# A change to a kernel

A Trainium2 kernel in Tile. Each change is traced through the code before it is run; then its result is given, and at the end why.

## The inputs

From the reference program:

~~~python
D_MODEL = 1024
BATCH = 1
SEQ = 1024
DEPTH = 1
HEAD_DIM = 64
ATTN_WIDTH = D_MODEL // 2
N_ATTN_HEADS = ATTN_WIDTH // HEAD_DIM
REC_WIDTH = D_MODEL - ATTN_WIDTH
REC_BLOCKS = 8
REC_BLOCK = REC_WIDTH // REC_BLOCKS
MIX_WIDTH = ATTN_WIDTH + REC_WIDTH
IN_WIDTH = 3 * ATTN_WIDTH + 2 * REC_WIDTH
REC_CONV = 4
LRU_C = 8.0
D_FF = 3 * D_MODEL
FFN_CONV = 3
WINDOW_DILATIONS = ((128, 1), (512, 4), (2048, 16))
BLOCK = 128
ROPE_THETA = 10000.0
EPS = 1e-6
NEG_INF = -1e30
kernel_name = "hybrid_dilated_attn_rglru_convffn"
_first_inputs = setup_inputs
_narrow_inputs = setup_inputs
~~~

The reference program's inputs, by name, type and shape:

~~~text
x: float32 [1, 1024, 1024]
positions: int32 [1, 1024]
g_mix: float32 [1, 1024]
w_in: float32 [1, 1024, 2560]
q_norm_g: float32 [1, 64]
k_norm_g: float32 [1, 64]
rec_conv_w: float32 [1, 4, 512]
rec_conv_b: float32 [1, 512]
w_rg: float32 [1, 8, 64, 64]
b_rg: float32 [1, 8, 64]
w_ig: float32 [1, 8, 64, 64]
b_ig: float32 [1, 8, 64]
lru_lambda: float32 [1, 512]
g_attn_out: float32 [1, 512]
g_rec_out: float32 [1, 512]
w_out: float32 [1, 1024, 1024]
g_ffn: float32 [1, 1024]
w_up: float32 [1, 1024, 6144]
ffn_conv_w: float32 [1, 3, 6144]
ffn_conv_b: float32 [1, 6144]
w_down: float32 [1, 3072, 1024]
~~~

## The kernel

This version passes the check below.

~~~python
from contextlib import ExitStack
import concourse.bass as bass
import concourse.tile as tile
from concourse import mybir
from concourse._compat import with_exitstack
F32 = mybir.dt.float32
F32R = mybir.dt.float32r
I32 = mybir.dt.int32
AF = mybir.ActivationFunctionType
OP = mybir.AluOpType
AX = mybir.AxisListType
PSUM = bass.MemoryType.PSUM
P = 128
S = 1024
D = 1024
NK = D // P
NT = S // P
H = 8
HD = 64
W = 512
DFF = 3072
NF = DFF // P
EPS = 1e-6
MAGIC = 12582912.0
INV2PI = 0.15915494309189535
PI2_1 = 6.28125
PI2_2 = 0.0019350051879882812
PI2_3 = 3.019916050561733e-07
PI = 3.1415925
E1 = 2.718281828459045
V_GMIX, V_GFFN, V_GATT, V_GREC = 0, 8, 16, 20
V_RCW, V_RCB, V_BRG, V_BIG, V_LAM = 24, 40, 44, 48, 52
V_FCW, V_FCB = 56, 200
NVEC = 248
NW2 = 9
NRAW = 3
C_MASK, C_MID, C_ID, C_ONE, C_SEL, C_BLK, C_FREQ = 0, 512, 640, 768, 896, 1024, 1028
NCST = 1060
@with_exitstack
def layer_kernel(ctx, tc, xT, xP, pos, vec, qkg, cst, w_in, w_rg, w_ig, w_out, w_up, w_down, out):
    nc = tc.nc
    V, A, G, T = nc.vector, nc.scalar, nc.gpsimd, nc.tensor
    def pool(name, side="left", space=bass.MemoryType.SB):
        st = ctx.enter_context(ExitStack())
        p = st.enter_context(tc.tile_pool(name=name, bufs=1, space=space, side=side, reuse_waits="tile"))
        return p, st
    cp, _ = pool("cp")
    sp, _ = pool("sp")
    pw, _ = pool("pw")
    py, _ = pool("py")
    dr = ctx.enter_context(tc.tile_pool(name="dr", bufs=1, space=bass.MemoryType.DRAM))
    pr, pr_close = pool("pr", "right")
    pa, pa_close = pool("pa", "right")
    pk, pk_close = pool("pk")
    ps, ps_close = pool("psA", space=PSUM)
    cur = [ps]
    nmm = [3]
    def big(p, tag, bufs, dt=F32):
        return p.tile([P, S], dt, name=tag, tag=tag, bufs=bufs)
    nw2 = [0]
    attn = [False]
    def w2():
        nw2[0] += 1
        second = nw2[0] % NW2 >= NW2 - 2 and not attn[0]
        t = pw.tile([P, 2, W], F32R, name="w2", tag="w2b" if second else "w2", bufs=2 if second else NW2 - 2)
        return t[:, 0, :], t[:, 1, :]
    def stg():
        return pw.tile([P, 2, W], F32R, name="stg", tag="stg", bufs=2)
    def mm(name="mm"):
        return cur[0].tile([P, S], F32, name=name, tag="mm", bufs=nmm[0])
    def sm(name="sm"):
        return cur[0].tile([P, W], F32, name=name, tag="sm", bufs=2)
    def cols(n, name, bufs=2):
        return sp.tile([P, n], F32, name=name, tag=name, bufs=bufs)
    def load_piece(src):
        raw = pw.tile([P, W], F32, name="raw", tag="raw", bufs=NRAW)
        nc.sync.dma_start(out=raw, in_=src)
        return raw
    def split_piece(raw, get=None):
        hi, lo = get or w2()
        A.activation(hi, raw, AF.Copy)
        V.tensor_tensor(lo, raw, hi.bitcast(F32), op=OP.subtract)
        return hi, lo
    def mm3(dst, wh, wl, xh, xl, first, last):
        T.matmul(dst, wh, xh, start=first, stop=False)
        T.matmul(dst, wh, xl, start=False, stop=False)
        T.matmul(dst, wl, xh, start=False, stop=last)
    CH = [slice(0, 512), slice(512, 1024)]
    def blocked(x):
        return x.rearrange("p (q r i) -> p q r i", r=4, i=32)
    def natural(x):
        return x.rearrange("p (q i r) -> p q r i", r=4, i=32)
    vecs = cp.tile([P, NVEC], F32, name="vecs")
    consts = cp.tile([P, NCST], F32, name="consts")
    qkgs = cp.tile([P, 2 * HD], F32, name="qkgs")
    posi = cp.tile([P, NT], I32, name="posi")
    mask = consts[:, C_MASK:C_MASK + 4 * P]
    mmid = consts[:, C_MID:C_MID + P]
    sel = consts[:, C_SEL:C_SEL + P]
    blk = consts[:, C_BLK:C_BLK + 4]
    ident = consts[:, C_ID:C_ID + P]
    ones = consts[:, C_ONE:C_ONE + P]
    freq = consts[:, C_FREQ:C_FREQ + 32]
    def vc(base, i):
        return vecs[:, base + i:base + i + 1]
    mh = cp.tile([P, 1], F32, name="mh")
    V.memset(mh, -0.5)
    warm = cp.tile([P, 1], F32, name="warm")
    A.activation(warm, mh, AF.Tanh)
    nc.sync.dma_start(out=vecs, in_=vec)
    def win_src(k, g):
        return w_in[k * P:(k + 1) * P, g * W:(g + 1) * W]
    xraw, wraw = [], []
    def load_x(k):
        x = big(pa, "xr", 4) if k < 4 else big(pr, "cv", 5)
        src = xP[k * P:(k + 1) * P, :]
        if k == 0:
            nc.sync.dma_start(out=x[:, CH[0]], in_=src[:, CH[0]])
            wraw.append(load_piece(win_src(k, 3)))
            nc.sync.dma_start(out=x[:, CH[1]], in_=src[:, CH[1]])
        else:
            nc.sync.dma_start(out=x, in_=src)
            wraw.append(load_piece(win_src(k, 3)))
        xraw.append(x)
    for k in range(4):
        load_x(k)
    nc.sync.dma_start(out=consts, in_=cst)
    nc.sync.dma_start(out=qkgs, in_=qkg)
    nc.sync.dma_start(out=posi, in_=pos)
    def rstd_cols(src, n, scale, name, bufs=2):
        ms = cols(n, name + "_m", bufs)
        V.tensor_scalar(ms, src, scale, EPS, op0=OP.mult, op1=OP.add)
        r = cols(n, name, bufs)
        G.tensor_tensor(r, ms, mh.to_broadcast([P, n]), op=OP.pow)
        return r
    def stat_cols(s2, p=None):
        p = sm("stat") if p is None else p
        for t in range(NT):
            T.matmul(p[:, t:t + 1], s2[:, t * P:(t + 1) * P], ones[:, 0:1], start=True, stop=True)
        return p
    def dg_tile():
        return cp.tile([P, W], F32, name="dg", tag="dg", bufs=2)
    def rows_of(r, dst, get=None):
        for c in range(2):
            dg = dg_tile()
            V.tensor_tensor(dg.rearrange("p (t j) -> p t j", j=P), ident.unsqueeze(1).to_broadcast([P, 4, P]),
                            r[:, c * 4:(c + 1) * 4].unsqueeze(2).to_broadcast([P, 4, P]), op=OP.mult)
            p = (get or sm)("rows")
            T.matmul(p, ones, dg, start=True, stop=True)
            A.activation(dst[:, CH[c]], p, AF.Copy)
    s2 = big(pa, "ga", 4)
    xh = [pk.tile([P, S], F32R, name=f"xh{k}") for k in range(NK)]
    xl = [pk.tile([P, S], F32R, name=f"xl{k}") for k in range(NK)]
    wxr, wgr = [], []
    xr01 = [mm("xr0"), mm("xr1")]
    for k in range(NK):
        x = xraw[k]
        cs = CH if k == 0 else [slice(0, S)]
        for i, c in enumerate(cs):
            A.activation(xh[k][:, c], x[:, c], AF.Copy, scale=vc(V_GMIX, k))
            if i == 0:
                wxr.append(split_piece(wraw[k]))
            V.scalar_tensor_tensor(xl[k][:, c], x[:, c], vc(V_GMIX, k), xh[k][:, c].bitcast(F32),
                                   op0=OP.mult, op1=OP.subtract)
        if k + 4 < NK:
            load_x(k + 4)
        for c in range(2):
            for f in range(2):
                mm3(xr01[f][:, CH[c]], wxr[k][0][:, f * P:(f + 1) * P], wxr[k][1][:, f * P:(f + 1) * P],
                    xh[k][:, CH[c]], xl[k][:, CH[c]], k == 0, k == NK - 1)
    for k in range(NK):
        if k == 0:
            A.activation(s2, xraw[k], AF.Square)
        else:
            sq = big(pa, "ga", 4)
            A.activation(sq, xraw[k], AF.Square)
            V.tensor_tensor(s2, s2, sq, op=OP.add)
    def proj_f(w, f, name):
        p = mm(name)
        for k in range(NK):
            for c in range(2):
                mm3(p[:, CH[c]], w[k][0][:, f * P:(f + 1) * P], w[k][1][:, f * P:(f + 1) * P],
                    xh[k][:, CH[c]], xl[k][:, CH[c]], k == 0, k == NK - 1)
        return p
    def rope_tables():
        n = NT * 32
        wk = big(pa, "ga", 4)
        ang, kf, r, c = (wk[:, i * n:(i + 1) * n] for i in range(4))
        posf = cols(NT, "posf", 1)
        V.tensor_copy(posf, posi)
        a3 = ang.rearrange("p (t j) -> p t j", j=32)
        V.tensor_tensor(a3, posf.unsqueeze(2).to_broadcast([P, NT, 32]),
                        freq.unsqueeze(1).to_broadcast([P, NT, 32]), op=OP.mult)
        V.tensor_scalar(kf, ang, INV2PI, MAGIC, op0=OP.mult, op1=OP.add)
        V.tensor_scalar(kf, kf, MAGIC, None, op0=OP.subtract)
        V.scalar_tensor_tensor(r, kf, -PI2_1, ang, op0=OP.mult, op1=OP.add)
        V.scalar_tensor_tensor(r, kf, -PI2_2, r, op0=OP.mult, op1=OP.add)
        V.scalar_tensor_tensor(r, kf, -PI2_3, r, op0=OP.mult, op1=OP.add)
        V.tensor_scalar(r, r, PI, -PI, op0=OP.min, op1=OP.max)
        V.scalar_tensor_tensor(c, r, -1.0, r, op0=OP.mult, op1=OP.max)
        V.tensor_scalar(c, c, -1.0, PI / 2, op0=OP.mult, op1=OP.add)
        A.activation(ang, r, AF.Sin)
        A.activation(kf, c, AF.Sin)
        sin3 = ang.rearrange("p (t j) -> p t j", j=32)
        cos3 = kf.rearrange("p (t j) -> p t j", j=32)
        gs = cols(4 * HD, "gs", 1)
        V.tensor_scalar(gs[:, 0:64], qkgs[:, 0:64], -0.125, None, op0=OP.mult)
        V.tensor_copy(gs[:, 64:128], qkgs[:, 64:128])
        V.tensor_scalar(gs[:, 128:256], gs[:, 0:128], -1.0, None, op0=OP.mult)
        tabs = []
        for i in range(2):
            t = big(pa, "ga", 4)
            ta = t[:, 0:512].rearrange("p (t j) -> p t j", j=HD)
            tb = t[:, 512:1024].rearrange("p (t j) -> p t j", j=HD)
            def gb(o):
                return gs[:, o:o + 32].unsqueeze(1).to_broadcast([P, NT, 32])
            V.tensor_tensor(ta[:, :, 0:32], cos3, gb(i * 64), op=OP.mult)
            V.tensor_tensor(ta[:, :, 32:64], cos3, gb(i * 64 + 32), op=OP.mult)
            V.tensor_tensor(tb[:, :, 0:32], sin3, gb(128 + i * 64 + 32), op=OP.mult)
            V.tensor_tensor(tb[:, :, 32:64], sin3, gb(i * 64), op=OP.mult)
            tabs.append((ta, tb))
        return tabs
    gws = []
    for i, wsrc in enumerate((w_rg, w_ig)):
        gw = pw.tile([P, 4, P], F32, name="raw", tag="raw", bufs=NRAW)
        V.memset(gw, 0.0)
        for par in range(2):
            nc.scalar.dma_start(out=gw[par * 64:(par + 1) * 64, :, par * 64:(par + 1) * 64],
                                in_=wsrc[par::2].rearrange("n c d -> c n d"))
        gh, gl_ = (x.rearrange("p (f c) -> p f c", c=P) for x in (lambda t: (t[:, 0, :], t[:, 1, :]))(stg()))
        A.activation(gh, gw, AF.Copy)
        V.tensor_tensor(gl_, gw, gh.bitcast(F32), op=OP.subtract)
        gws.append((gh, gl_))
    pstat = stat_cols(s2)
    rcol = rstd_cols(pstat[:, 0:NT], NT, 1.0 / D, "rcol", 1)
    xr_ps = [xr01[0], xr01[1], proj_f(wxr, 2, "xr2")]
    rB = big(pa, "ga", 4)
    rows_of(rcol, rB)
    lam = vecs[:, V_LAM:V_LAM + 4]
    spt = cols(4, "spt", 1)
    e1 = cols(4, "e1", 1)
    z = cols(4, "z", 1)
    z2 = cols(4, "z2", 1)
    base = cp.tile([P, 1], F32, name="base")
    V.memset(base, E1)
    V.scalar_tensor_tensor(z, lam, -1.0, lam, op0=OP.mult, op1=OP.min)
    G.tensor_tensor(e1, base.to_broadcast([P, 4]), z, op=OP.pow)
    V.tensor_scalar(z, e1, 2.0, None, op0=OP.add)
    V.reciprocal(z, z)
    V.tensor_tensor(z, z, e1, op=OP.mult)
    V.tensor_tensor(z2, z, z, op=OP.mult)
    V.tensor_scalar(spt, z2, 1.0 / 17, 1.0 / 15, op0=OP.mult, op1=OP.add)
    for q in (13, 11, 9, 7, 5, 3, 1):
        V.tensor_tensor(spt, spt, z2, op=OP.mult)
        V.tensor_scalar(spt, spt, 1.0 / q, None, op0=OP.add)
    V.tensor_tensor(spt, spt, z, op=OP.mult)
    V.tensor_scalar(z, lam, -1.0, 0.0, op0=OP.mult, op1=OP.max)
    V.scalar_tensor_tensor(spt, spt, 2.0, z, op0=OP.mult, op1=OP.add)
    V.tensor_scalar(spt, spt, 2.0, None, op0=OP.mult)
    hb = cols(8, "hb", 1)
    V.tensor_scalar(hb, vecs[:, V_BRG:V_BRG + 8], 0.5, None, op0=OP.mult)
    ns4 = cols(4, "ns4", 1)
    V.tensor_scalar(ns4, spt, -2.0, None, op0=OP.mult)
    xs = [None] * 4
    xc = [None] * 4
    gl = [None] * 4
    late = [None] * 4
    def rec_evac(f, p):
        xs[f] = big(pa, "xr", 4)
        if f == 0:
            y = big(pr, "cv", 5)
            A.activation(y, p, AF.Copy)
            p = y
        V.tensor_tensor(natural(xs[f]), blocked(p), blocked(rB), op=OP.mult)
    def rec_conv(f):
        x, y = xs[f], big(pr, "cv", 5)
        A.activation(y, x, AF.Identity, bias=vc(V_RCB, f), scale=vc(V_RCW, 3 * 4 + f))
        for j in (1, 2, 3):
            V.scalar_tensor_tensor(y[:, j:], x[:, 0:S - j], vc(V_RCW, (3 - j) * 4 + f), y[:, j:],
                                   op0=OP.mult, op1=OP.add)
        hi, lo = big(pr, "cv", 5, F32R), big(pr, "cv", 5, F32R)
        A.activation(hi, y, AF.Copy)
        V.tensor_tensor(lo, y, hi.bitcast(F32), op=OP.subtract)
        xc[f] = (y, hi, lo)
    def rec_gates(f):
        y, hi, lo = xc[f]
        th = []
        for i in range(2):
            p = mm("gate")
            for c in range(2):
                mm3(p[:, CH[c]], gws[i][0][:, f, :], gws[i][1][:, f, :], hi[:, CH[c]], lo[:, CH[c]], True, True)
            t = big(pr, "lt", 3)
            A.activation(t, p, AF.Tanh, bias=hb[:, i * 4 + f:i * 4 + f + 1], scale=0.5)
            th.append(t)
        t, ti = th
        e = big(pr, "lt", 3)
        A.activation(e, t, AF.Exp, bias=ns4[:, f:f + 1], scale=ns4[:, f:f + 1])
        A.activation(t, t, AF.Tanh, bias=spt[:, f:f + 1], scale=spt[:, f:f + 1])
        A.activation(e, e, AF.Copy, bias=0.5, scale=0.5)
        V.scalar_tensor_tensor(ti, ti, 1.0, y, op0=OP.add, op1=OP.mult)
        V.tensor_tensor(e, e, t, op=OP.mult)
        A.activation(t, e, AF.Copy, bias=1.0, scale=-2.0)
        V.scalar_tensor_tensor(e, e, 1.0, e, op0=OP.subtract, op1=OP.mult)
        late[f] = (t, ti, e)
    def rec_scan(f):
        t, ti, e = late[f]
        A.activation(e, e, AF.Sqrt, scale=-1.0)
        V.tensor_tensor(ti, ti, e, op=OP.mult)
        V.tensor_tensor_scan(e, t, ti, 0.0, op0=OP.mult, op1=OP.add)
        A.activation(gl[f], gl[f], AF.Gelu_apprx_tanh)
        V.tensor_tensor(gl[f], gl[f], e, op=OP.mult)
    def gr_evac(f, p):
        g = big(py, "gl", 4)
        V.tensor_tensor(natural(g), blocked(p), blocked(rB), op=OP.mult)
        gl[f] = g
    def rec_norm():
        s2r = big(pr, "cv", 5)
        A.activation(s2r, gl[0], AF.Square)
        for f in range(1, 4):
            sq = big(pr, "cv", 5)
            A.activation(sq, gl[f], AF.Square)
            V.tensor_tensor(s2r, s2r, sq, op=OP.add)
        pst = stat_cols(s2r)
        rr = rstd_cols(pst[:, 0:NT], NT, 1.0 / 512, "rrec", 1)
        rrB = big(pr, "cv", 5)
        rows_of(rr, rrB)
        for f in range(4):
            V.scalar_tensor_tensor(gl[f], gl[f], vc(V_GREC, f), rrB, op0=OP.mult, op1=OP.mult)
    def pieces(g):
        return [split_piece(load_piece(win_src(k, g))) for k in range(NK)]
    def proj_t(w, tp, name):
        p = mm(name)
        for k in range(NK):
            for j in range(2):
                ts = slice((2 * tp + j) * P, (2 * tp + j + 1) * P)
                o = p[:, CH[j]]
                T.matmul(o, xh[k][:, ts], w[k][0], start=k == 0, stop=False)
                T.matmul(o, xl[k][:, ts], w[k][0], start=False, stop=False)
                T.matmul(o, xh[k][:, ts], w[k][1], start=False, stop=k == NK - 1)
        return p
    def qk_norm_rope(p, tp, tab, last=False):
        y, sq = big(pa, "xr", 4), big(pa, "ga", 4)
        for j in range(2):
            A.activation(y[:, CH[j]], p[:, CH[j]], AF.Copy, scale=rcol[:, 2 * tp + j:2 * tp + j + 1])
        A.activation(sq, y, AF.Square)
        y3 = y.rearrange("p (h d) -> p h d", d=HD)
        ss = cols(16, "ss")
        V.tensor_reduce(out=ss, in_=sq.rearrange("p (h d) -> p h d", d=HD), axis=AX.X, op=OP.add)
        r = rstd_cols(ss, 16, 1.0 / HD, "qkr")
        V.tensor_tensor(y3, y3, r.unsqueeze(2).to_broadcast([P, 16, HD]), op=OP.mult)
        ta, tb = tab
        for j in range(2):
            t = 2 * tp + j
            yj = y3[:, j * H:(j + 1) * H, :]
            sj = sq.rearrange("p (h d) -> p h d", d=HD)[:, j * H:(j + 1) * H, :]
            for a, b in ((0, 32), (32, 0)):
                V.tensor_tensor(sj[:, :, a:a + 32], yj[:, :, b:b + 32],
                                tb[:, t:t + 1, a:a + 32].to_broadcast([P, H, 32]), op=OP.mult)
            V.tensor_tensor(yj, yj, ta[:, t:t + 1, :].to_broadcast([P, H, HD]), op=OP.mult)
        (V if last else G).tensor_tensor(y, y, sq, op=OP.add)
        return y
    stores = {n: [dr.tile([P, 2, S], F32R, name=f"{n}{f}") for f in range(4)] for n in "kq"}
    def to_feature(ys, half, name):
        for f in range(4):
            p = sm("tr")
            for j in range(4):
                T.transpose(p[:, j * P:(j + 1) * P], ys[j // 2][:, (j % 2) * W + f * P:(j % 2) * W + (f + 1) * P], ident)
            st = stg()
            A.activation(st[:, 0, :], p, AF.Copy)
            V.tensor_tensor(st[:, 1, :], p, st[:, 0, :].bitcast(F32), op=OP.subtract)
            nc.gpsimd.dma_start(out=stores[name][f][:, :, CH[half]], in_=st)
    vs = []
    def v_evac(p, t):
        v = big(pr, "cv" if t < 5 else "lt", 5 if t < 5 else 3, F32R).rearrange("p (h d) -> p h d", d=P)
        r = rcol[:, t:t + 1]
        pv_ = p.rearrange("p (h d) -> p h d", d=HD)
        A.activation(v[:, :, 0:HD], pv_, AF.Copy, scale=r)
        V.scalar_tensor_tensor(v[:, :, HD:P], pv_, r, v[:, :, 0:HD].bitcast(F32), op0=OP.mult, op1=OP.subtract)
        vs.append(v)
    wgr = pieces(4)
    for f in range(3):
        rec_evac(f, xr_ps[f])
    rec_conv(0)
    rec_evac(3, proj_f(wxr, 3, "xr3"))
    gr_evac(0, proj_f(wgr, 0, "gr"))
    rec_conv(1)
    rec_gates(0)
    tabs = rope_tables()
    gr_evac(1, proj_f(wgr, 1, "gr"))
    rec_scan(0)
    rec_conv(2)
    gr_evac(2, proj_f(wgr, 2, "gr"))
    rec_gates(1)
    rec_scan(1)
    rec_conv(3)
    wk = pieces(1)
    gr_evac(3, proj_f(wgr, 3, "gr"))
    rec_gates(2)
    rec_scan(2)
    ys = [qk_norm_rope(proj_t(wk, 0, "k"), 0, tabs[1])]
    rec_gates(3)
    rec_scan(3)
    ys.append(qk_norm_rope(proj_t(wk, 1, "k"), 1, tabs[1]))
    p = proj_t(wk, 2, "k")
    rec_norm()
    to_feature(ys, 0, "k")
    ys = [qk_norm_rope(p, 2, tabs[1])]
    wq = pieces(0)
    ys.append(qk_norm_rope(proj_t(wk, 3, "k"), 3, tabs[1]))
    p = proj_t(wq, 0, "q")
    to_feature(ys, 1, "k")
    ys = [qk_norm_rope(p, 0, tabs[0])]
    ys.append(qk_norm_rope(proj_t(wq, 1, "q"), 1, tabs[0]))
    p = proj_t(wq, 2, "q")
    to_feature(ys, 0, "q")
    ys = [qk_norm_rope(p, 2, tabs[0])]
    wv = pieces(2)
    ys.append(qk_norm_rope(proj_t(wq, 3, "q"), 3, tabs[0], True))
    p = proj_t(wv, 0, "v")
    for t in range(2):
        v_evac(p[:, CH[t]], t)
    to_feature(ys, 1, "q")
    p = proj_t(wv, 1, "v")
    for t in range(2):
        v_evac(p[:, CH[t]], 2 + t)
    ps_close.close()
    pa_close.close()
    attn[0] = True
    pq, pq_close = pool("pq", "right")
    pb, psb_close = pool("psB", space=PSUM)
    def split_big(src, hi, lo, g=None):
        if g is None:
            A.activation(hi, src, AF.Copy)
            V.tensor_tensor(lo, src, hi.bitcast(F32), op=OP.subtract)
        else:
            A.activation(hi, src, AF.Copy, scale=g)
            V.scalar_tensor_tensor(lo, src, g, hi.bitcast(F32), op0=OP.mult, op1=OP.subtract)
    mixr = []
    x2d = [dr.tile([P, S], F32, name=f"x2d{d}") for d in range(8)]
    def wo_load(d, c):
        return split_piece(load_piece(w_out[d, :, c * W:(c + 1) * W]))
    def wo_mm(p, c, w, mix):
        for f in range(4):
            q = slice(f * P, (f + 1) * P)
            mm3(p, w[0][:, q], w[1][:, q], mix[f][0][:, CH[c]], mix[f][1][:, CH[c]], f == 0, f == 3)
    fill = {}
    def wo_tile():
        return pb.tile([P, W], F32, name="wo", tag="wo", bufs=1)
    def filler(n):
        d, c = divmod(n, 2)
        if c == 0:
            x = big(py, "gl", 4)
            nc.sync.dma_start(out=x, in_=xT[d * P:(d + 1) * P, :])
            fill[d] = (x, split_piece(load_piece(w_out[d, :, W:2 * W])))
        x, w = fill[d]
        p = wo_tile()
        wo_mm(p, c, w, mixr)
        V.tensor_tensor(x[:, CH[c]], x[:, CH[c]], p, op=OP.add)
        if c == 1:
            nc.sync.dma_start(out=x2d[d], in_=x)
    def stacks(h):
        f, r = h // 2, slice((h % 2) * 64, (h % 2 + 1) * 64)
        qs, kd, kl = (big(pb_ if h % 2 else pq, "so" if h % 2 else "se", 3, F32R) for _ in range(3))
        nc.gpsimd.dma_start(out=qs[0:64, :], in_=stores["q"][f][r, 0, :])
        nc.gpsimd.dma_start(out=kd[0:64, :], in_=stores["k"][f][r, 0, :])
        nc.gpsimd.dma_start(out=kd[64:128, :], in_=stores["k"][f][r, 0, :])
        nc.gpsimd.dma_start(out=qs[64:128, :], in_=stores["q"][f][r, 1, :])
        nc.gpsimd.dma_start(out=kl[0:64, :], in_=stores["k"][f][r, 1, :])
        return qs, kd, kl
    def tp_tile():
        return pb.tile([P, W], F32, name="t", tag="t", bufs=3)
    def swap_in(src):
        x = cols(16, "sx", 3)
        V.tensor_tensor(x.rearrange("p (c b) -> p c b", b=4), src.unsqueeze(2).to_broadcast([P, 4, 4]),
                        blk.unsqueeze(1).to_broadcast([P, 4, 4]), op=OP.mult)
        return x
    def swap_mm(x):
        p = tp_tile()
        T.matmul(p[:, 0:16], sel, x, start=True, stop=True)
        return p
    def swap_out(p):
        y = cols(16, "sy", 3)
        V.tensor_tensor(y.rearrange("p (c b) -> p c b", b=4), p[:, 0:16].rearrange("p (c b) -> p c b", b=4),
                        blk.unsqueeze(2).to_broadcast([P, 4, 4]), op=OP.mult)
        d = cols(4, "sd", 6)
        V.tensor_reduce(out=d, in_=y.rearrange("p (c b) -> p b c", b=4), axis=AX.X, op=OP.add)
        return d
    K0 = [0, 0, 0, 0, 3, 4, 4, 4]
    UNITS = [None, (0, 1), (2,), (3,), (4, 5), (6,), (7,)]
    GROUPS = [[(q, 0) for q in range(4)], [(q, 1) for q in range(1, 4)], [(2, 2), (3, 2), (3, 3), (4, 3)],
              [(q, 4) for q in range(4, 8)], [(q, 5) for q in range(5, 8)], [(6, 6), (7, 6), (7, 7)],
              [(None, r) for r in range(4)]]
    sts, hd, ls, af, s2a, mixa = {}, {}, [None] * 4, [None] * 4, [], []
    def head_start(h):
        if h % 2 == 0:
            ls[h // 2] = cols(16, "l")
        qm = pw.tile([P, W], F32R, name="qm", tag="raw", bufs=NRAW)
        (A.copy if h == 0 else G.tensor_copy)(qm.rearrange("p (r q i) -> p q r i", r=4, i=32), blocked(sts[h][0][:, CH[1]]))
        hd[h] = {"loc": {}, "nm": cols(8, "nm", 3), "nmm": cols(4, "nmm", 3), "lm": cols(4, "lm", 3), "qm": qm}
    def score(h, u):
        d = hd[h]
        qs, kd, kl = sts[h]
        p = pb.tile([P, W], F32, name="s", tag="s", bufs=2)
        if u == 0:
            for r in range(4):
                c = slice(r * P, (r + 1) * P)
                q = d["qm"][:, c]
                T.matmul(p[:, c], q, blocked(kd[:, CH[0]])[:, :, r, :], start=True, stop=False)
                T.matmul(p[:, c], q[0:64], blocked(kl[0:64, CH[0]])[:, :, r, :], start=False, stop=True)
        else:
            c0 = 0
            for qb in UNITS[u]:
                q, k = slice(qb * P, (qb + 1) * P), slice(K0[qb] * P, (qb + 1) * P)
                n = k.stop - k.start
                T.matmul(p[:, c0:c0 + n], qs[:, q], kd[:, k], start=True, stop=False)
                T.matmul(p[:, c0:c0 + n], qs[0:64, q], kl[0:64, k], start=False, stop=True)
                c0 += n
        d["s", u] = p
    def mask_min(h, u):
        d = hd[h]
        p = d.pop(("s", u))
        x = pq.tile([P, W], F32, name="p", tag="pmid" if u == 0 else "p", bufs=2 if u == 0 else 6)
        if u == 0:
            d["pm"] = x
            for r in range(4):
                c = slice(r * P, (r + 1) * P)
                V.tensor_tensor_reduce(out=x[:, c], in0=p[:, c], in1=mmid, scale=1.0, scalar=3e38,
                                       op0=OP.add, op1=OP.min, accum_out=d["nmm"][:, r:r + 1])
            return
        c0 = 0
        for qb in UNITS[u]:
            n = (qb + 1 - K0[qb]) * P
            V.tensor_tensor_reduce(out=x[:, c0:c0 + n], in0=p[:, c0:c0 + n], in1=mask[:, 4 * P - n:4 * P], scale=1.0,
                                   scalar=3e38, op0=OP.add, op1=OP.min, accum_out=d["nm"][:, qb:qb + 1])
            d["loc"][qb] = (x, c0, n)
            c0 += n
    def all_min(h, u):
        if u >= 4:
            d = hd[h]
            q0, q1 = UNITS[u][0], UNITS[u][-1] + 1
            V.tensor_tensor(d["nm"][:, q0:q1], d["nm"][:, q0:q1], d["nmb"][:, q0 - 4:q1 - 4], op=OP.min)
    def row_exp(h, u):
        d = hd[h]
        for qb in UNITS[u]:
            x, c0, n = d["loc"][qb]
            i = qb * 2 + h % 2
            A.activation(x[:, c0:c0 + n], x[:, c0:c0 + n], AF.Exp, bias=d["nm"][:, qb:qb + 1], scale=-1.0,
                         accum_out=ls[h // 2][:, i:i + 1])
    def mid_exp(h, r):
        d = hd[h]
        c = slice(r * P, (r + 1) * P)
        A.activation(d["pm"][:, c], d["pm"][:, c], AF.Exp, bias=d["nmc"][:, r:r + 1], scale=-1.0,
                     accum_out=d["lm"][:, r:r + 1])
    def turn(h, g):
        d = hd[h]
        p = tp_tile()
        for n, (q, k) in enumerate(GROUPS[g]):
            x, c0 = (d["pm"], k * P) if q is None else (d["loc"][q][0], d["loc"][q][1] + (k - K0[q]) * P)
            T.transpose(p[:, n * P:(n + 1) * P], x[:, c0:c0 + P], ident)
        d["t", g] = p
    def p_hi(h, g):
        d, n = hd[h], len(GROUPS[g]) * P
        d["x", g] = w2()
        A.activation(d["x", g][0][:, 0:n], d["t", g][:, 0:n], AF.Copy)
    def p_lo(h, g):
        d, n = hd[h], len(GROUPS[g]) * P
        hi, lo = d["x", g]
        V.tensor_tensor(lo[:, 0:n], d.pop(("t", g))[:, 0:n], hi[:, 0:n].bitcast(F32), op=OP.subtract)
    def p_v(h, g):
        d = hd[h]
        def pv(k, g, a, n, c0, first=False, last=False):
            for m in range(2):
                T.matmul(d["o"][:, c0:c0 + n], vs[k][:, h, :], d["x", g][m][:, a:a + n],
                         start=first and m == 0, stop=last and m == 1)
        if g in (0, 3):
            d["o"] = pb.tile([P, W], F32, name="o", tag="o", bufs=2)
        if g == 0:
            pv(0, 0, 0, 512, 0, first=True)
        elif g == 1:
            pv(1, 1, 0, 384, 128)
        elif g == 2:
            pv(2, 2, 0, 256, 256)
            pv(3, 2, 256, 128, 384, last=True)
        elif g == 3:
            pv(4, 3, 0, 512, 0, first=True)
            pv(3, 2, 384, 128, 0)
        elif g == 4:
            pv(5, 4, 0, 384, 128)
        elif g == 5:
            pv(6, 5, 0, 256, 256)
            pv(7, 5, 256, 128, 384)
        else:
            for r in range(4):
                for m in range(2):
                    T.matmul(blocked(d["o"])[:, :, r, :], yv[r][:, h, :], d["x", 6][m][:, r * P:(r + 1) * P],
                             start=False, stop=r == 3 and m == 1)
    def out_copy(h):
        t = pw.tile([P, W], F32, name="ot", tag="raw", bufs=NRAW)
        A.activation(t[0:64, :], hd[h]["o"][64:128, :], AF.Copy)
        hd[h]["ot"] = (hd[h]["o"], t)
    def out_add(h, c):
        f, i = h // 2, h % 2
        o, t = hd[h].pop("ot")
        if i == 0 and c == 0:
            af[f] = big(pb_, "af", 4)
        V.tensor_tensor(natural(af[f][i * 64:(i + 1) * 64, CH[c]]), blocked(o[0:64, :]), blocked(t[0:64, :]), op=OP.add)
    lbs = {}
    def inv_l(f):
        rl = cols(16, "rl")
        V.reciprocal(rl, ls[f])
        for c in range(2):
            lbs[c] = dg_tile()
            V.tensor_copy(lbs[c].rearrange("p (a d) -> p a d", d=HD), rl[:, c * 8:(c + 1) * 8].unsqueeze(2).to_broadcast([P, 8, HD]))
    def inv_turn(c):
        p = tp_tile()
        for j in range(4):
            T.transpose(p[:, j * P:(j + 1) * P], lbs[c][:, j * P:(j + 1) * P], ident)
        lbs[c] = p
    def inv_mul(f, c):
        a = natural(af[f][:, CH[c]])
        V.tensor_tensor(a, a, blocked(lbs.pop(c)), op=OP.mult)
    def inv_sq(f, c):
        if f == 0:
            if c == 0:
                s2a.append(big(pb_, "s2a", 1))
            A.activation(s2a[0][:, CH[c]], af[f][:, CH[c]], AF.Square)
        else:
            sq = dg_tile()
            A.activation(sq, af[f][:, CH[c]], AF.Square)
            G.tensor_tensor(s2a[0][:, CH[c]], s2a[0][:, CH[c]], sq, op=OP.add)
    def mix_r(f):
        mixr.append((big(pb_, "mr", 8, F32R), big(pb_, "mr", 8, F32R)))
        split_big(gl[f], *mixr[f])
    def mix_a(f):
        n = 2 * f
        t = [big(pr, "cv" if n + m < 5 else "lt", 5 if n + m < 5 else 3, F32R) for m in range(2)]
        mixa.append(t)
        split_big(af[f], *t, g=vc(V_GATT, f))
    fl = {}
    def fill_load(d):
        x = big(py, "gl", 4)
        nc.sync.dma_start(out=x, in_=xT[d * P:(d + 1) * P, :])
        fl[d] = [x, load_piece(w_out[d, :, W:2 * W])]
    def fill_split(d):
        t = pq.tile([P, 2, W], F32R, name="wf", tag="wf", bufs=1)
        fl[d][1] = split_piece(fl[d][1], (t[:, 0, :], t[:, 1, :]))
    def fill_mm(n, part):
        d, c = divmod(n, 2)
        if part == 0:
            fl["p", n] = wo_tile()
        wh, wl = fl[d][1]
        for i in range(4 * part, 4 * part + 4):
            f, m = divmod(i, 3)
            w, x = ((wh, 0), (wh, 1), (wl, 0))[m]
            T.matmul(fl["p", n], w[:, f * P:(f + 1) * P], mixr[f][x][:, CH[c]], start=i == 0, stop=i == 11)
    def fill_add(n):
        d, c = divmod(n, 2)
        x = fl[d][0]
        V.tensor_tensor(x[:, CH[c]], x[:, CH[c]], fl["p", n], op=OP.add)
        if c == 1:
            nc.sync.dma_start(out=x2d[d], in_=x)
    def v_stream(t0, t1):
        for t in range(t0, t1):
            p = tp_tile()
            ts = slice(t * P, (t + 1) * P)
            for k in range(NK):
                for n, (x, w) in enumerate(((xh[k], wv[k][0]), (xl[k], wv[k][0]), (xh[k], wv[k][1]))):
                    T.matmul(p, x[:, ts], w, start=k == 0 and n == 0, stop=k == NK - 1 and n == 2)
                    yield
            v_evac(p, t)
    def run(gen, n):
        for _ in range(n):
            if next(gen, 0) == 0:
                break
    yv = []
    def y_load(r):
        y = stg() if r < 2 else pw.tile([P, 2, W], F32R, name="yv", tag="w2b", bufs=2)
        y = y.rearrange("p a w -> p (a w)")
        for k in range(4):
            nc.gpsimd.dma_start(out=y[32 * k:32 * (k + 1), :], in_=vs[k][32 * r:32 * (r + 1)].rearrange("p h d -> p (h d)"))
        yv.append(y.rearrange("p (h d) -> p h d", d=P))
    NS = 7
    ENG = {mybir.EngineType.PE, mybir.EngineType.DVE, mybir.EngineType.Activation, mybir.EngineType.Pool}
    with tc.manual_schedule(engines=ENG):
        sts[0] = stacks(0)
        vgen = v_stream(4, 8)
        run(vgen, 50)
        y_load(0)
        y_load(1)
        head_start(0)
        for step in range(-NS, H * NS + NS):
            R, t = divmod(step, NS)
            n = R + 1
            back, front, rest = 0 <= R < H, n < H, 0 < R <= H
            if step == 0:
                run(vgen, 1000)
                pk_close.close()
                pb_, pb_close = pool("pb")
                sts[1] = stacks(1)
                y_load(2)
                y_load(3)
                head_start(1)
            if t == 1 and 0 <= R and R + 2 < H:
                sts[R + 2] = stacks(R + 2)
            if back:
                turn(R, t)
            if back and t == 4:
                out_copy(R)
            if rest and t == 1:
                out_copy(R - 1)
            hu = (R, 6) if t == 0 else (n, t - 1)
            if 0 <= hu[0] < H:
                mask_min(*hu)
            if back:
                p_hi(R, t)
            if front:
                score(n, t)
            if 0 <= hu[0] < H:
                all_min(*hu)
            if front:
                if t == 1:
                    hd[n]["x1"] = swap_in(hd[n]["nmm"])
                if t == 2:
                    hd[n]["x1"] = swap_mm(hd[n]["x1"])
                    hd[n]["nmb"] = swap_out(hd[n]["x1"])
                if 3 <= t <= 6:
                    row_exp(n, t - 2)
            if back:
                d = hd[R]
                if t == 0:
                    d["x2"] = swap_in(d["nm"][:, 4:8])
                if t in (0, 1):
                    row_exp(R, t + 5)
                if t == 1:
                    d["x2"] = swap_mm(d["x2"])
                    d["nmc"] = swap_out(d["x2"])
                if t in (2, 3):
                    for r in (2 * t - 4, 2 * t - 3):
                        mid_exp(R, r)
                if t == 4:
                    d["x3"] = swap_in(d["lm"])
                if t == 5:
                    d["x3"] = swap_mm(d["x3"])
                    lb = swap_out(d["x3"])
                    l4 = ls[R // 2].rearrange("p (q i) -> p i q", i=2)[:, R % 2, 4:8]
                    V.tensor_tensor(l4, l4, lb, op=OP.add)
            if rest and R % 2 == 0:
                f = R // 2 - 1
                if t == 2:
                    inv_l(f)
                if t in (3, 4):
                    inv_turn(t - 3)
                    inv_mul(f, t - 3)
                    inv_sq(f, t - 3)
            if step < 0:
                run(vgen, 8)
            if 1 <= R < H and t == 3:
                fill_add(2 * R - 2)
            if 1 <= R < H and t == 6:
                fill_add(2 * R - 1)
            if 1 <= R < H and t < 6:
                fill_mm(2 * (R - 1) + t // 3, t % 3)
            if back and t == 4:
                out_add(R, 0)
            if rest and t == 1:
                out_add(R - 1, 1)
            if back:
                p_lo(R, t)
            if R == 0 and 1 <= t < 5:
                mix_r(t - 1)
            if R < H - 1 and back and t == 2:
                fill_load(R)
            if R < H - 1 and back and t == 6:
                fill_split(R)
            if back and t == 3 and R + 2 < H:
                head_start(R + 2)
            if R == H - 1 and t in (3, 5, 6):
                mix_a({3: 0, 5: 1, 6: 2}[t])
            if back and t > 0:
                p_v(R, t - 1)
            if rest and t == 0:
                p_v(R - 1, 6)
        mix_a(3)
    attn[0] = False
    nfill = 14
    pstat = stat_cols(s2a[0], tp_tile())
    ra = rstd_cols(pstat[:, 0:NT], NT, 1.0 / 512, "ra", 1)
    raB = big(py, "gl", 4)
    rows_of(ra, raB, lambda n: tp_tile())
    for n in range(nfill, 16):
        filler(n)
    psb_close.close()
    pb_close.close()
    pq_close.close()
    px, _ = pool("px")
    ps, ps_close = pool("psC", space=PSUM)
    cur[0] = ps
    x2, h2 = [], []
    s2f = big(py, "gl", 4)
    def wo_attn(d, p, w, fs):
        for f in fs:
            q = slice(f * P, (f + 1) * P)
            for c in range(2):
                mm3(p[:, CH[c]], w[0][:, q], w[1][:, q], mixa[f][0][:, CH[c]], mixa[f][1][:, CH[c]], f == 0, f == 3)
    def wo_out(d, p):
        x = px.tile([P, S], F32, name=f"x2{d}")
        nc.sync.dma_start(out=x, in_=x2d[d])
        m = big(py, "gl", 4)
        V.tensor_tensor(m, p, raB, op=OP.mult)
        V.tensor_tensor(x, x, m, op=OP.add)
        x2.append(x)
        hi, lo = (px.tile([P, S], F32R, name=f"h{n}{d}") for n in "hl")
        split_big(x, hi, lo, vc(V_GFFN, d))
        h2.append((hi, lo))
        if d == 0:
            A.activation(s2f, x, AF.Square)
        else:
            A.activation(m, x, AF.Square)
            G.tensor_tensor(s2f, s2f, m, op=OP.add)
    first = []
    for d in range(3):
        w = wo_load(d, 0)
        p = mm("wo")
        wo_attn(d, p, w, range(3))
        first.append((p, w))
    for d in range(8):
        if d < 3:
            p, w = first[d]
            wo_attn(d, p, w, (3,))
        else:
            w = wo_load(d, 0)
            p = mm("wo")
            wo_attn(d, p, w, range(4))
        wo_out(d, p)
    pr_close.close()
    pm, pm_close = pool("pm", "right")
    def g4(name, dt=F32):
        return big(pm, "ma", 8, dt)
    def up_load(ft):
        return [split_piece(load_piece(w_up[ft, :, c * W:(c + 1) * W])) for c in range(2)]
    def up_mm(wu):
        p = mm("up")
        for k in range(NK):
            wh, wl = wu[k // 4]
            q = (k % 4) * P
            for c in range(2):
                mm3(p[:, CH[c]], wh[:, q:q + P], wl[:, q:q + P], h2[k][0][:, CH[c]], h2[k][1][:, CH[c]],
                    k == 0, k == NK - 1)
        return p
    def ffn_conv(p, ft):
        u, y = big(py, "gl", 4), g4("y")
        V.tensor_tensor(u, p, rfB, op=OP.mult)
        A.activation(y, u, AF.Identity, bias=vc(V_FCB, ft), scale=vc(V_FCW, 2 * 48 + ft))
        for j in (1, 2):
            V.scalar_tensor_tensor(y[:, j:], u[:, 0:S - j], vc(V_FCW, (2 - j) * 48 + ft), y[:, j:],
                                   op0=OP.mult, op1=OP.add)
        return y
    GRP = 2
    gbuf = {}
    def up_gate(ft):
        yg = ffn_conv(up_mm(up_load(ft)) if ft else up0, ft)
        A.activation(yg, yg, AF.Gelu_apprx_tanh)
        return yg
    def up_up(ft, yg):
        yu = ffn_conv(up_mm(up_load(NF + ft)), NF + ft)
        V.tensor_tensor(yg, yg, yu, op=OP.mult)
        hi, lo = g4("gh", F32R), g4("glo", F32R)
        split_big(yg, hi, lo)
        gbuf[ft] = (hi, lo)
    def down(g):
        fts = range(g * GRP, (g + 1) * GRP)
        wd = {ft: [split_piece(load_piece(w_down[ft * P:(ft + 1) * P, c * W:(c + 1) * W])) for c in range(2)] for ft in fts}
        final = g == NF // GRP - 1
        def part(d, p, fs):
            for ft in fs:
                wh, wl = wd[ft][d // 4]
                q = (d % 4) * P
                gh, glo = gbuf[ft]
                for c in range(2):
                    mm3(p[:, CH[c]], wh[:, q:q + P], wl[:, q:q + P], gh[:, CH[c]], glo[:, CH[c]],
                        ft == fts[0], ft == fts[-1])
        early = {}
        if final:
            for d in range(3):
                early[d] = mm("dn")
                part(d, early[d], fts[:1])
        for d in range(8):
            if d in early:
                p = early[d]
                part(d, p, fts[1:])
            else:
                p = mm("dn")
                part(d, p, fts)
            for c in (CH if final else [slice(0, S)]):
                V.tensor_tensor(x2[d][:, c], x2[d][:, c], p[:, c], op=OP.add)
                if final:
                    nc.sync.dma_start(out=out[d * P:(d + 1) * P, c], in_=x2[d][:, c])
    up0 = up_mm(up_load(0))
    pf = stat_cols(s2f)
    rf = rstd_cols(pf[:, 0:NT], NT, 1.0 / D, "rf", 1)
    rfB = big(py, "gl", 4)
    rows_of(rf, rfB)
    for ft in range(NF):
        yg = up_gate(ft)
        if ft == 1:
            ps_close.close()
            cur[0], _ = pool("psD", space=PSUM)
            nmm[0] = 4
        if ft % GRP == 0 and ft:
            down(ft // GRP - 1)
        up_up(ft, yg)
    down(NF // GRP - 1)
def _consts():
    import numpy as np
    c = np.zeros((P, NCST), np.float32)
    s = np.arange(S)
    tok = s // P * P + s % 32 * 4 + s % P // 32
    def logc(delta):
        cnt = ((delta >= 0) & (delta <= 128)).astype(np.int64)
        cnt += (delta >= 0) & (delta <= 512) & (delta % 4 == 0)
        cnt += (delta >= 0) & (delta <= 2048) & (delta % 16 == 0)
        return np.where(cnt > 0, -np.log(np.maximum(cnt, 1)), 1e30)
    c[:, C_MASK:C_MASK + 4 * P] = logc(tok[384:512, None] - tok[None, 0:512])
    g = np.arange(P)
    mid = logc(512 + 4 * (g[:, None] - g[None, :]))
    mid[0:32, 96:128] = 1e30
    c[:, C_MID:C_MID + P] = mid
    c[:, C_SEL:C_SEL + P] = g[:, None] % 32 == g[None, :] % 32
    c[:, C_BLK:C_BLK + 4] = g[:, None] // 32 == np.arange(4)[None, :]
    c[:, C_ID:C_ID + P] = np.eye(P)
    c[:, C_ONE:C_ONE + P] = 1.0
    c[:, C_FREQ:C_FREQ + 32] = (np.float32(10000.0) ** (-np.arange(32, dtype=np.float32) / np.float32(32)))[None, :]
    return c
def kernel(**inputs):
    import numpy as np
    import concourse.bacc as bacc
    from concourse.bass_utils import run_bass_kernel_spmd
    a = {k: np.asarray(v) for k, v in inputs.items()}
    def col(v):
        v = v.reshape(-1, P)
        return np.ascontiguousarray(v.T)
    vec = np.concatenate([
        col(a["g_mix"][0]), col(a["g_ffn"][0]), col(a["g_attn_out"][0]), col(a["g_rec_out"][0]),
        col(a["rec_conv_w"][0]), col(a["rec_conv_b"][0]), col(a["b_rg"][0]), col(a["b_ig"][0]),
        col(a["lru_lambda"][0]), col(a["ffn_conv_w"][0]), col(a["ffn_conv_b"][0])], axis=1)
    qkg = np.broadcast_to(np.concatenate([a["q_norm_g"][0], a["k_norm_g"][0]])[None, :], (P, 2 * HD))
    ins = {
        "xT": a["x"][0].T,
        "xP": a["x"][0].T.reshape(D, NT, 32, 4).transpose(0, 1, 3, 2).reshape(D, S),
        "pos": a["positions"][0].reshape(NT, 32, 4).transpose(0, 2, 1).reshape(NT, P).T,
        "vec": vec,
        "qkg": qkg,
        "cst": _consts(),
        "w_in": a["w_in"][0],
        "w_rg": a["w_rg"][0],
        "w_ig": a["w_ig"][0],
        "w_out": a["w_out"][0].reshape(8, P, 8, P).transpose(2, 1, 0, 3).reshape(8, P, 1024),
        "w_up": a["w_up"][0].reshape(8, P, 48, P).transpose(2, 1, 0, 3).reshape(48, P, 1024),
        "w_down": a["w_down"][0],
    }
    ins = {k: np.ascontiguousarray(v) for k, v in ins.items()}
    nc = bacc.Bacc("TRN2", target_bir_lowering=False, num_devices=1)
    arrays, args = {}, []
    for k, v in ins.items():
        arrays[f"in_{k}_dram"] = v
        args.append(nc.dram_tensor(f"in_{k}_dram", v.shape, mybir.dt.from_np(v.dtype), kind="ExternalInput").ap())
    args.append(nc.dram_tensor("out_0_dram", (D, S), F32, kind="ExternalOutput").ap())
    with tile.TileContext(nc, schedule_with_timeline_sim=True) as tc:
        layer_kernel(tc, *args)
    r = run_bass_kernel_spmd(nc, [arrays], core_ids=[0])
    return np.ascontiguousarray(r.results[0]["out_0_dram"].T)[None]
~~~

## The check

Each version is built for the chip and then run in the instruction-level simulator with its race detector on. The run must end, and the outputs must be finite and agree with the reference within bounds. A version can fail by a data race, a semaphore race, a deadlock, NaN or inf, wrong values, a read of memory that it has not written, or a refusal by the build. The simulator fills memory that was never written with NaN and refuses most reads of bytes that still belong to an earlier tile. Tile gives a tile its slot at its first write; tiles of one tag take their slots in the order in which the code first writes them, while other ready work may be reordered; a deadlock over slots is found when the kernel is built.

## Change 1, to the kernel above

~~~diff
--- before.py
+++ after.py
@@ -495,7 +495,7 @@
         if h % 2 == 0:
             ls[h // 2] = cols(16, "l")
         qm = pw.tile([P, W], F32R, name="qm", tag="raw", bufs=NRAW)
-        (A.copy if h == 0 else G.tensor_copy)(qm.rearrange("p (r q i) -> p q r i", r=4, i=32), blocked(sts[h][0][:, CH[1]]))
+        (A.copy if h < 2 else G.tensor_copy)(qm.rearrange("p (r q i) -> p q r i", r=4, i=32), blocked(sts[h][0][:, CH[1]]))
         hd[h] = {"loc": {}, "nm": cols(8, "nm", 3), "nmm": cols(4, "nmm", 3), "lm": cols(4, "lm", 3), "qm": qm}
     def score(h, u):
         d = hd[h]
@@ -604,6 +604,10 @@
         if i == 0 and c == 0:
             af[f] = big(pb_, "af", 4)
         V.tensor_tensor(natural(af[f][i * 64:(i + 1) * 64, CH[c]]), blocked(o[0:64, :]), blocked(t[0:64, :]), op=OP.add)
+    def swap_l(h):
+        lb = swap_out(hd[h]["x3"])
+        l4 = ls[h // 2].rearrange("p (q i) -> p i q", i=2)[:, h % 2, 4:8]
+        V.tensor_tensor(l4, l4, lb, op=OP.add)
     lbs = {}
     def inv_l(f):
         rl = cols(16, "rl")
@@ -659,15 +663,16 @@
         V.tensor_tensor(x[:, CH[c]], x[:, CH[c]], fl["p", n], op=OP.add)
         if c == 1:
             nc.sync.dma_start(out=x2d[d], in_=x)
-    def v_stream(t0, t1):
-        for t in range(t0, t1):
-            p = tp_tile()
-            ts = slice(t * P, (t + 1) * P)
-            for k in range(NK):
+    def v_stream():
+        ps4 = [tp_tile(), tp_tile(), tp_tile(), wo_tile()]
+        for k in range(NK):
+            for j in range(4):
+                ts = slice((4 + j) * P, (5 + j) * P)
                 for n, (x, w) in enumerate(((xh[k], wv[k][0]), (xl[k], wv[k][0]), (xh[k], wv[k][1]))):
-                    T.matmul(p, x[:, ts], w, start=k == 0 and n == 0, stop=k == NK - 1 and n == 2)
+                    T.matmul(ps4[j], x[:, ts], w, start=k == 0 and n == 0, stop=k == NK - 1 and n == 2)
                     yield
-            v_evac(p, t)
+        for j in range(4):
+            v_evac(ps4[j], 4 + j)
     def run(gen, n):
         for _ in range(n):
             if next(gen, 0) == 0:
@@ -679,107 +684,106 @@
         for k in range(4):
             nc.gpsimd.dma_start(out=y[32 * k:32 * (k + 1), :], in_=vs[k][32 * r:32 * (r + 1)].rearrange("p h d -> p (h d)"))
         yv.append(y.rearrange("p (h d) -> p h d", d=P))
-    NS = 7
+    NS, V0, VN = 7, 40, 8
     ENG = {mybir.EngineType.PE, mybir.EngineType.DVE, mybir.EngineType.Activation, mybir.EngineType.Pool}
     with tc.manual_schedule(engines=ENG):
         sts[0] = stacks(0)
-        vgen = v_stream(4, 8)
-        run(vgen, 50)
-        y_load(0)
-        y_load(1)
+        vgen = v_stream()
+        run(vgen, V0)
         head_start(0)
         for step in range(-NS, H * NS + NS):
             R, t = divmod(step, NS)
             n = R + 1
             back, front, rest = 0 <= R < H, n < H, 0 < R <= H
+            nxt = divmod(step + 1, NS)
+            d = hd.get(R)
             if step == 0:
-                run(vgen, 1000)
-                pk_close.close()
-                pb_, pb_close = pool("pb")
                 sts[1] = stacks(1)
-                y_load(2)
-                y_load(3)
                 head_start(1)
+                for r in range(4):
+                    y_load(r)
             if t == 1 and 0 <= R and R + 2 < H:
                 sts[R + 2] = stacks(R + 2)
-            if back:
-                turn(R, t)
+            if t == 4 and 0 <= R and R + 2 < H:
+                head_start(R + 2)
+            if R == 0 and t == 2 or 0 < R < H - 1 and t == 2:
+                fill_load(R)
             if back and t == 4:
                 out_copy(R)
             if rest and t == 1:
                 out_copy(R - 1)
+            if back:
+                p_hi(R, t)
+            if front and 3 <= t <= 6:
+                row_exp(n, t - 2)
+            if back and t in (0, 1):
+                row_exp(R, t + 5)
+            if back and t in (3, 4):
+                mid_exp(R, 2 * t - 6)
+                mid_exp(R, 2 * t - 5)
             hu = (R, 6) if t == 0 else (n, t - 1)
             if 0 <= hu[0] < H:
                 mask_min(*hu)
+                all_min(*hu)
+            if back and t == 2:
+                d["nmc"] = swap_out(d["x2"])
+            if front and t == 3:
+                hd[n]["nmb"] = swap_out(hd[n]["x1"])
+            if rest and t == 0:
+                swap_l(R - 1)
+            if back and t == 0:
+                d["x2"] = swap_in(d["nm"][:, 4:8])
+            if front and t == 1:
+                hd[n]["x1"] = swap_in(hd[n]["nmm"])
+            if back and t == 5:
+                d["x3"] = swap_in(d["lm"])
             if back:
-                p_hi(R, t)
-            if front:
-                score(n, t)
-            if 0 <= hu[0] < H:
-                all_min(*hu)
-            if front:
-                if t == 1:
-                    hd[n]["x1"] = swap_in(hd[n]["nmm"])
-                if t == 2:
-                    hd[n]["x1"] = swap_mm(hd[n]["x1"])
-                    hd[n]["nmb"] = swap_out(hd[n]["x1"])
-                if 3 <= t <= 6:
-                    row_exp(n, t - 2)
-            if back:
-                d = hd[R]
-                if t == 0:
-                    d["x2"] = swap_in(d["nm"][:, 4:8])
-                if t in (0, 1):
-                    row_exp(R, t + 5)
-                if t == 1:
-                    d["x2"] = swap_mm(d["x2"])
-                    d["nmc"] = swap_out(d["x2"])
-                if t in (2, 3):
-                    for r in (2 * t - 4, 2 * t - 3):
-                        mid_exp(R, r)
-                if t == 4:
-                    d["x3"] = swap_in(d["lm"])
-                if t == 5:
-                    d["x3"] = swap_mm(d["x3"])
-                    lb = swap_out(d["x3"])
-                    l4 = ls[R // 2].rearrange("p (q i) -> p i q", i=2)[:, R % 2, 4:8]
-                    V.tensor_tensor(l4, l4, lb, op=OP.add)
-            if rest and R % 2 == 0:
-                f = R // 2 - 1
-                if t == 2:
-                    inv_l(f)
-                if t in (3, 4):
-                    inv_turn(t - 3)
-                    inv_mul(f, t - 3)
-                    inv_sq(f, t - 3)
-            if step < 0:
-                run(vgen, 8)
+                p_lo(R, t)
+            if back and t == 5:
+                out_add(R, 0)
+            if rest and t == 2:
+                out_add(R - 1, 1)
             if 1 <= R < H and t == 3:
                 fill_add(2 * R - 2)
             if 1 <= R < H and t == 6:
                 fill_add(2 * R - 1)
+            if R < H - 1 and back and t == 6:
+                fill_split(R)
+            if rest and R % 2 == 0:
+                f = R // 2 - 1
+                if t == 3:
+                    inv_l(f)
+                if t in (5, 6):
+                    inv_mul(f, t - 5)
+                    inv_sq(f, t - 5)
+            if R == 0 and 1 <= t < 5:
+                mix_r(t - 1)
+            if R == H - 1 and t in (3, 5, 6):
+                mix_a({3: 0, 5: 1, 6: 2}[t])
+            if front:
+                score(n, t)
+            if step < 0:
+                run(vgen, VN)
+                if t == NS - 1:
+                    run(vgen, 1000)
+                    pk_close.close()
+                    pb_, pb_close = pool("pb")
             if 1 <= R < H and t < 6:
                 fill_mm(2 * (R - 1) + t // 3, t % 3)
-            if back and t == 4:
-                out_add(R, 0)
-            if rest and t == 1:
-                out_add(R - 1, 1)
-            if back:
-                p_lo(R, t)
-            if R == 0 and 1 <= t < 5:
-                mix_r(t - 1)
-            if R < H - 1 and back and t == 2:
-                fill_load(R)
-            if R < H - 1 and back and t == 6:
-                fill_split(R)
-            if back and t == 3 and R + 2 < H:
-                head_start(R + 2)
-            if R == H - 1 and t in (3, 5, 6):
-                mix_a({3: 0, 5: 1, 6: 2}[t])
+            if back and t == 1:
+                d["x2"] = swap_mm(d["x2"])
+            if front and t == 2:
+                hd[n]["x1"] = swap_mm(hd[n]["x1"])
+            if back and t == 6:
+                d["x3"] = swap_mm(d["x3"])
+            if rest and R % 2 == 0 and t in (4, 5):
+                inv_turn(t - 4)
             if back and t > 0:
                 p_v(R, t - 1)
             if rest and t == 0:
                 p_v(R - 1, 6)
+            if 0 <= nxt[0] < H:
+                turn(*nxt)
         mix_a(3)
     attn[0] = False
     nfill = 14
~~~

### Trace

1. The diff, hunk by hunk.
   - `head_start`: the `qm` copy (tag `raw`, 3 slots) now runs on ScalarE for heads 0 and 1.
   - New `swap_l(h)`: reads `hd[h]["x3"]` (a `t` bank) and adds into `ls`.
   - `v_stream`: four accumulators at once, `ps4 = [tp_tile(), tp_tile(), tp_tile(), wo_tile()]`, with k outermost. It touches PSUM tags `t` (3) and `wo` (1) and evacuates only at the end.
   - Constants: `NS, V0, VN = 7, 40, 8`.
   - Before the loop: 40 stream matmuls, then `head_start(0)`. The `y_load` calls move to step 0.
   - Loop: `fill_load`, `head_start(R + 2)`, `row_exp`, `mid_exp`, `mask_min`/`all_min`, `swap_out`, `swap_in`, `p_lo`, `out_add` and the `inv_*` calls move. PE work comes late in the step, and `turn` runs one step ahead through `nxt`. The stream is drained, `pk` closed and `pb` opened at step -1.

2. PSUM space. psB holds `s` 2, `t` 3, `wo` 1 and `o` 2, which is 8 banks of 2 KiB. No tag changes its slot count, so the space is as before.

3. Stream count. There are 8 k, 4 j and 3 products, so 96 yields. 40 before the loop and 8 in each of steps -7 to -1 give 40 + 56 = 96. `next` returns None at each yield, and None is not 0, so `run` does not stop early. The four `v_evac` calls follow the 96th yield, so only `run(vgen, 1000)` at t = 6 (step -1) issues them. Each j has its own bank, so a `start=True` clears no neighbour's bits; the Trainium skill's PSUM page states that the clear covers the whole bank.

4. Who holds the `t` slots? The stream's matmuls 1, 4 and 7 are the first writes of `ps4[0]`, `ps4[1]` and `ps4[2]`. All lie among the first 40, so all three `t` slots are taken before step -7. Matmul 10 takes the single `wo` slot. Each tile is still to be written at k = 7 and is read by `v_evac` only at step -1. No `t` slot is free during steps -7 to -1, up to the evacuation.

5. Does anything else ask for a `t` tile in that time?
   - Step -7: `divmod(-7, 7)` = (-1, 0), n = 0, `front` true. `score(0, 0)` writes an `s` tile, then 8 stream matmuls follow (48 in all). `nxt` = (-1, 1), so there is no `turn`.
   - Step -6: t = 1. `mask_min(0, 0)` runs, then `swap_in(hd[0]["nmm"])` on VectorE, `score(0, 1)`, and 8 more matmuls (56).
   - Step -5: t = 2. `score(0, 2)`, 8 more (64), and then `if front and t == 2:` runs `hd[n]["x1"] = swap_mm(hd[n]["x1"])` with n = 0. `swap_mm` does `p = tp_tile()` and `T.matmul(p[:, 0:16], sel, x, ...)`. This is the fourth `t` tile, and its first write is on TensorE.

6. Can that matmul get a slot? It needs one of `ps4[0..2]` released, hence its `v_evac` reads done. Those reads need `ps4[j]` finished, that is, the k = 7 matmuls. After 64 yields, k = 0 to 4 are complete (60) and k = 5 has 4 of 12 products. The 32 remaining matmuls are written after `swap_mm`, at steps -4 to -1.

7. Could TensorE run the 32 first? The block is `with tc.manual_schedule(engines=ENG):` and `ENG` contains `EngineType.PE`, so TensorE's instructions keep the written order. The Trainium skill's TensorE page says that matmuls start and complete in program order and that only LDWEIGHTS is pulled ahead; no queue effect lets the stream's matmuls pass. The cycle is: `swap_mm` waits for a `t` slot; the slot waits for `v_evac`; `v_evac` waits for the last stream matmul; that one stands behind `swap_mm` on TensorE. This does not depend on timing.

8. Did the old code have the same cycle? Its `v_stream` held one `t` tile at a time and evacuated after each 24 matmuls. The swap at step -5 then found a slot among three. The cycle comes with the new `ps4`.

9. Readiness of the moved statistics. `nmb` is made at t = 3 from the `swap_mm` at t = 2, and its first reader is `all_min(n, 4)` at t = 5. `nmc` is made at t = 2 and `mid_exp` reads it at t = 3 and 4. `x3` goes `swap_in` t = 5, `swap_mm` t = 6, `swap_l(R - 1)` at the next t = 0, before `inv_l` at t = 3. The names are all set before they are read.

10. Early `turn`. `turn(R, 0)` is issued at step (R-1, 6) and needs units 1 to 3, exponentiated at t = 3, 4 and 5. `turn(R, 3)`, issued at t = 2, needs unit 6, done at t = 1. `turn(R, 6)`, issued at t = 5, needs `mid_exp` at t = 3 and 4. In each case the exponent comes earlier in code, and Tile tracks the dependency.

11. `o` and `raw`. `p_v(R, 3)` at t = 4 takes the `o` slot that `out_add(R - 1, 1)` gave up at t = 2. `p_v(R + 1, 0)` at t = 1 takes the one given up by `out_add(R, 0)` at t = 5. In `raw`, `qm` of head 0 is last read at step -7 and that of head 1 at step 0, ahead of `head_start(2)` at t = 4.

12. `pb_` is opened at step -1, before `stacks(1)` at step 0 uses it. The `y_load` sources `vs[0..3]` were written before the block. `A.copy` from SBUF to SBUF is legal on ScalarE. `d = hd.get(R)` is None only for R outside the heads, where no `d[...]` is used.

13. Weighing. Steps 9 to 12 leave no competing fault. The slot cycle of steps 4 to 7 is met at step -5 on every schedule that keeps TensorE's written order. A deadlock over slots is found when the kernel is built, so the forecast is a deadlock at the swap matmul of head 0. The remaining doubt is whether the manual schedule holds TensorE strictly to code order.

Verdict before the run: it deadlocks (chance of passing: 4 in 100).

### Result

The version deadlocked.

~~~text
DeadlockException: Deadlock detected!
Tile gl_2193 (needed by I-2194, InstDMACopy from kernel.py::646) is waiting for a slot of tag 'gl' (without tag= or offset=, a tile's tag is its name) of pool 'py' (bufs=4); all of that tag's slots are held by gl_592, gl_706, gl_771, gl_902.
Tile t_2010 (needed by I-2011, InstMatmult from kernel.py::479) is waiting for a slot of tag 't' (without tag= or offset=, a tile's tag is its name) of pool 'psB' (bufs=3); all of that tag's slots are held by t_1909, t_1910, t_1911.
If the tiles on a line above must be live at the same time, raise bufs= for their tag or give some of them another tag.
  line 972, in kernel: with tile.TileContext(nc, schedule_with_timeline_sim=True) as tc:
~~~

## Trying a fix

Steps 4 to 7 found it: `t_2010` is the `swap_mm` tile, I-2011 its matmul, and `t_1909` to `t_1911` are `ps4[0..2]`. The `gl` line likely follows: `fill_load(0)` waits for `mix_r(0)`. One accumulator must leave tag `t`; tag `o` stays unused until step 1.

~~~diff
--- before.py
+++ after.py
@@ -665,5 +665,5 @@
             nc.sync.dma_start(out=x2d[d], in_=x)
     def v_stream():
-        ps4 = [tp_tile(), tp_tile(), tp_tile(), wo_tile()]
+        ps4 = [tp_tile(), tp_tile(), pb.tile([P, W], F32, name="o", tag="o", bufs=2), wo_tile()]
         for k in range(NK):
             for j in range(4):
~~~

The stream now holds two `t` slots, so `swap_mm` at step -5 takes the third, read by `swap_out` at step -4. `v_evac` frees the borrowed `o` bank at step -1, before `p_v(0, 0)` at step 1. PSUM stays at 8 banks. Later steps need at most two new `t` tiles each, after the earlier ones are read. The risk left is a second fault in the reordered loop that the deadlock hid; recounts of `raw`, `p`, `dg` and `gl` show none. Chance of passing: 88 in 100.

The patched version passed the check.

The pass confirms that moving one accumulator to tag `o` removes the slot cycle, and the `gl` wait went with it; the patched version was not run on a chip. The patch cures the fault. All four accumulators stay open with k outermost, so nothing of the change is given up; one otherwise idle `o` bank is borrowed until the evacuation. The second `o` slot could have taken another accumulator. No run tested the moved calls alone.

## Why change 1 failed

The deciding rule comes from the message and the code: a tile waits for a slot of its own tag, while the engines named in `manual_schedule(engines=ENG)` keep the written order. When the release of every slot of a tag depends on work that stands behind the new tile's first write in that order, no slot ever comes free for it.

On a chip. The build stops while the instructions are being ordered, so no program exists and nothing reaches a chip.

The trace in hindsight. Steps 4 to 7 decided it, and step 8 gives the right contrast with the old stream. One link in step 7 is overstated: the `v_evac` that would free the first `t` slot waits for the last matmul of `ps4[0]`, the 87th, and not for the last stream matmul, the 96th. Both are written behind the swap, so the cycle stands. Step 1 says that the `y_load` calls move to step 0; only `y_load(0)` and `y_load(1)` move, since the other two were already there, and the forecast does not rest on it. Step 13 left open whether the manual schedule holds TensorE to code order; the reported deadlock, with exactly three `t` holders, agrees with that but does not settle it. The trace did not foresee the `gl` line; the patched version leaves the `gl` code alone and passes, so that wait was a consequence. Steps 10 and 11 concern lines that the patched version keeps, and its pass agrees with them.

To carry over. When an accumulation loop under a manual schedule is reordered so that several tiles stay open across steps, count each tag's slots at every other first write before the evacuation, and see that one is free, or comes free without work that is ordered behind that write.
